# A change to a kernel

A Trainium2 kernel in raw Bass. Each change is traced through the code before it is run; then its result is given, and at the end why.

## The inputs

From the reference program:

~~~python
D_MODEL = 1024
BATCH = 1
SEQ = 256
DEPTH = 1
DEC_BATCH = 8
DEC_SEQ = 1
PAST_LEN = 256
PAGE_SIZE = 128
HEAD_DIM = 64
N_HEADS = D_MODEL // HEAD_DIM
ATTN_WIDTH = N_HEADS * HEAD_DIM
ROT_DIM = HEAD_DIM // 4
ROPE_THETA = 500000.0
MOBA_BLOCK = 256
MOBA_TOPK = 3
Q_CHUNK = 64
SSM_HEAD_DIM = 64
SSM_WIDTH = D_MODEL
SSM_HEADS = SSM_WIDTH // SSM_HEAD_DIM
SSM_GROUPS = 2
D_STATE = 128
CONV_W = 4
SSD_CHUNK = 128
CONV_DIM = SSM_WIDTH + 2 * SSM_GROUPS * D_STATE
MIX_WIDTH = ATTN_WIDTH + SSM_WIDTH
IN_COLS = 3 * ATTN_WIDTH + SSM_WIDTH + CONV_DIM + SSM_HEADS
PEER_HEADS = 8
PEER_NKEYS = 128
PEER_EXPERTS = PEER_NKEYS * PEER_NKEYS
PEER_QDIM = 256
PEER_TOPK = 16
PEER_CHUNK = 256
EPS = 1e-6
NEG_INF = -1e30
kernel_name = 'hybrid_moba_ssd_peer_step'
~~~

The reference program's inputs, by name, type and shape:

~~~text
x_prompt: float32 [1, 256, 1024]
x_sample: float32 [8, 1, 1024]
cache_k: float32 [1, 20, 128, 16, 64]
cache_v: float32 [1, 20, 128, 16, 64]
page_table: int32 [8, 2]
state_conv: float32 [1, 8, 3, 1536]
state_ssm: float32 [1, 8, 16, 64, 128]
g_mix: float32 [1, 1024]
w_in: float32 [1, 1024, 5648]
conv_w: float32 [1, 4, 1536]
conv_b: float32 [1, 1536]
dt_bias: float32 [1, 16]
a_log: float32 [1, 16]
d_skip: float32 [1, 16]
g_attn: float32 [1, 1024]
g_ssd: float32 [1, 1024]
w_out: float32 [1, 2048, 1024]
g_ffn: float32 [1, 1024]
peer_wq: float32 [1, 1024, 2048]
peer_keys: float32 [1, 8, 2, 128, 128]
peer_u: float32 [1, 16384, 1024]
peer_v: float32 [1, 16384, 1024]
g_final: float32 [1024]
~~~

## The kernel

This version passes the check below. Parts that the changes do not touch are left out, as marked.

~~~python
import math
from contextlib import ExitStack
import numpy as np
import concourse.bass as bass
from concourse import mybir
ALU = mybir.AluOpType
ACT = mybir.ActivationFunctionType
F32 = mybir.dt.float32
F32R = mybir.dt.float32r
BF16 = mybir.dt.bfloat16
U32 = mybir.dt.uint32
I32 = mybir.dt.int32
AX_X = mybir.AxisListType.X
P = 128
D = 1024
KD = D // P
TP = 256
NB = 8
NT = TP + NB
TT = TP // P
TILES = TT + 1
HD = 64
NH = 16
PAST = 256
PAGE = 128
NPG = PAST // PAGE
ROT = HD // 4
GROUPS = 2
CONV_W = 4
CONV_CH = 12
X0, Z0 = 0, CONV_CH
Q0, K0, V0 = (Z0 + KD * n for n in (1, 2, 3))
B0, C0 = X0 + KD, X0 + KD + GROUPS
PROJ = 4 * KD + CONV_CH
MIXC = 2 * KD
PH = 8
NKEY = 128
TOPK = 16
RING = 4
HS, NS = 4, 6
SIDE, SPAN = 4, 32
NQ = NB // SIDE
SLOTS, KU, VU = 3, KD, 2 * NPG * NQ
WIN = 2 * NH - 2
N_IN, N_OUT, N_Q = PROJ, KD * MIXC // KD, 2 * PH
EPS = 1e-6
SCALE = HD ** -0.5
# ... lines 48 to 52 left out
HL = 4
# ... lines 54 to 63 left out
C_ID, C_ONE, C_IOTA, C_LAST, C_ROPS, C_AM, C_CM = np.cumsum([0, P, P, P, NT, NT, 3 * P]).tolist()
# ... lines 65 to 69 left out
(P_GMIX, P_CW, P_CB, P_DSK, P_GAT, P_GSSD, P_GFFN, P_GFIN, P_DTB, P_ALOG) = np.cumsum(
    [0, KD, CONV_CH * CONV_W, CONV_CH, KD, KD, KD, KD, KD, 1]).tolist()
P_ALL = P_ALOG + 1
# ... lines 73 to 76 left out
    half = ROT // 2
# ... lines 78 to 99 left out
def build(nc, t):
    ctx = ExitStack()
    with ctx:
        def sb(name, shape, dt=F32, where=ctx):
            return where.enter_context(nc.sbuf_tensor(name, shape, dt))
        def ps(name, where, shape=(P, 512)):
            return where.enter_context(nc.psum_tensor(name, list(shape), F32))
        stage_sems = []
        def sem(name):
            stage_sems.append(nc.alloc_semaphore(name=name))
            return stage_sems[-1]
        def lasting(name):
            return nc.alloc_semaphore(name=name)
# ... lines 113 to 117 left out
        par = sb("par", [P, P_ALL])
# ... lines 119 to 123 left out
        ones = cst[:, C_ONE:C_ONE + P]
        iota = cst[:, C_IOTA:C_IOTA + P]
        ring_full = [lasting(f"ring_full{s}") for s in range(RING)]
        ring_used = [lasting(f"ring_used{s}") for s in range(RING)]
        def chain(eng, name):
            s, n = sem(name), [0]
            def link(*ins):
                for x in ins:
                    x.then_inc(s, 1)
                n[0] += len(ins)
                eng.wait_ge(s, n[0])
# ... lines 135 to 137 left out
            def link(*ins):
                for x in ins:
                    x.then_inc(s, 1)
                n[0] += len(ins)
                eng.wait_ge(s, base + n[0])
# ... lines 143 to 151 left out
        mix = sb("mix", [P, MIXC, NT], where=st)
        with ExitStack() as early:
            proj = sb("proj", [P, PROJ, NT], where=early)
# ... lines 155 to 162 left out
        xn = sb("xn", [P, KD, NT], where=st)
# ... lines 164 to 174 left out
        with ExitStack() as early:
            ssd = sb("ssd", [P, 2 * TT * GROUPS * P + 4 * TP + 8 * P], where=early)
# ... lines 177 to 184 left out
        pick = sb("pick", [P, KD, NH], where=st)
        qk6 = sb("qk6", [P, KD, NB], where=st)
        s6 = sb("s6", [P, 8, NQ], where=st)
        fe = sb("fe", [P, 2, NB], where=st)
        o6 = sb("o6", [P, KD, NB], where=st)
        ptab = sb("ptab", [1, NB * NPG], I32, where=st)
        def part(flat, at, *shape):
            n = math.prod(shape)
            names = "abcde"[:len(shape)]
            flat = flat[:, at:at + n]
            if len(shape) == 1:
                return flat
            return flat.rearrange(f"p ({' '.join(names)}) -> p {' '.join(names)}", **dict(zip(names[1:], shape[1:])))
        wide = bcb[:].rearrange("p a g b n -> p (a g b n)")
# ... lines 199 to 205 stand in the diff
        brow = part(room[0:NB], NS * D - 2 * GROUPS * P, 2 * GROUPS, P)
        cv = part(room, spot, 2, TP)
        old_s = part(room, spot + 2 * TP, CONV_CH, NB, CONV_W - 1)
        spot += 2 * TP + CONV_CH * NB * (CONV_W - 1)
        conv_s = part(room, spot, CONV_CH, NB, CONV_W)
        cs4 = part(room, spot + CONV_CH * NB * CONV_W, CONV_CH, NB, CONV_W)
        cvs = part(room, spot + 2 * CONV_CH * NB * CONV_W, CONV_CH, NB)
        dtw = part(att[0:NH], 0, 6, NT)
        tmp = part(att, 0, 2, NT)
# ... lines 215 to 217 left out
        rr = part(att, 2 * NT + TP, 4, NT)
        cb, btok = part(ssd, 0, TT, GROUPS, P), part(ssd, 4 * P, TT, GROUPS, P)
        dec, wgt, xtok = part(ssd, 8 * P, 2, TP), part(ssd, 12 * P, 2, TP), part(ssd, 16 * P, TT, P)
        eb, cs, xw = part(ssd, 18 * P, 2, P), part(ssd, 20 * P, 2, P), part(ssd, 22 * P, TT, P)
        flat5, flatp, flath = (x[:].rearrange(f"p {n} -> p ({n})") for x, n in ((u5, "b n"), (up, "b n"), (hs, "s b n")))
        sel6 = part(wide, KD * NT, KD, P)
        q6w = part(rstd[:].rearrange("p a n -> p (a n)"), 0, 2, NB, WIN)
# ... lines 225 to 231 stand in the diff
                return mixr[:, k]
            return mixs[:, k - KD // 2] if KD // 2 <= k < KD else mixr[:, MIXC + k if k < KD else MIXC + k - KD // 2]
        pj = [ps(f"pj{i}", st) for i in range(2)]
# ... lines 235 to 241 stand in the diff
            outs[0] += n
            return eng.dma_start(dst, src).then_inc(out_done, 16)
        x_in = [sem(f"x_in{n}") for n in range(4)]
        (cst_in, par_in, wdt_in, cmx_in, sel_in, old_in, ptab_in) = map(sem, (
            "cst_in", "par_in", "wdt_in", "cmx_in", "sel_in", "old_in", "ptab_in"))
        squared, summed, var1, root1, normed, pj_copied = map(sem, ("squared", "summed", "var1", "root1", "normed", "pj_copied"))
        dt_ready, dt_a, dt_b, dt_c, dt_d, dec_in, dd_exp, te_in, te_out, acs_ready, tok_ready, tok_copied = map(sem, (
            "dt_ready", "dt_a", "dt_b", "dt_c", "dt_d", "dec_in", "dd_exp", "te_in", "te_out", "acs_ready", "tok_ready",
            "tok_copied"))
        conv_done, silu_done, convs_done, silus_done, cb_ready, cb_copied, dd_done, dds_done, xdt_done, bc_ready, bc_copied, bc_kept, bc_in = map(
            sem, ("conv_done", "silu_done", "convs_done", "silus_done", "cb_ready", "cb_copied", "dd_done", "dds_done",
                  "xdt_done", "bc_ready", "bc_copied", "bc_kept", "bc_in"))
        hs_full = [sem(f"hs_full{s}") for s in range(HS)]
        hs_out = [sem(f"hs_out{s}") for s in range(HS)]
        decayed, fed, st_done, ys_done = map(sem, ("decayed", "fed", "st_done", "ys_done"))
        acs_kept, bcx_in, x_turned, x_copied, xw_ready, d_ready, eb_ready, e_ready, w_ready, hb_ready, h0_copied, h1_done, y_ready, y_done = map(
            sem, ("acs_kept", "bcx_in", "x_turned", "x_copied", "xw_ready", "d_ready", "eb_ready", "e_ready", "w_ready", "hb_ready",
                  "h0_copied", "h1_done", "y_ready", "y_done"))
        sw_free, qk_ready, s_ready, maxed, expd, p_ready, p_turned, pt_copied, o_ready, o_copied = map(sem, (
# ... lines 261 to 267 stand in the diff
             "pt6_ready", "pts_ready", "cleared6", "diffs6", "rates6", "fe_ready", "spread6", "v6_ready", "v6_masked", "att_s"))
        pre_s, pre_p, pre_l, pre1, xg_done, early_out = map(sem, ("pre_s", "pre_p", "pre_l", "pre1", "xg_done", "early_out"))
        sums_read, o_hi, o_lo, o_used, mix_hi, mix_lo = map(sem, (
            "sums_read", "out_hi", "out_lo", "out_used", "mix_hi", "mix_lo"))
        raw_o = ring[:].rearrange("p s k n -> p (s k n)").rearrange("p (r n) -> p r n", r=RAW)
        (z_done, gated, sq_s, sum_s, var_s, root_s, mixed_s, sq_p, sum_p, var_p, root_p, mixed_p, sq_l, sum_l, var_l, root_l,
         mixed_l, res_done) = map(sem, (
# ... lines 275 to 278 left out
        with nc.Block() as block:
            @block.sync
            def _(sp):
                for n in range(4):
                    sp.dma_start(res[:, 2 * n:2 * n + 2], t["x"][:, 2 * n:2 * n + 2]).then_inc(x_in[n], 16)
                def tile(i):
                    s = i % RING
                    sp.wait_ge(ring_used[s], i // RING + 1)
                    sp.dma_start(ring[:, s], t["w_ring"][i].rearrange("p (a b) -> p a b", a=KD)).then_inc(ring_full[s], 16)
                def state(c):
                    s = c % HS
                    if c >= HS:
                        sp.wait_ge(hs_out[s], 16 * (c // HS))
                        sp.wait_ge(ys_done, c - HS + 1)
                    sp.dma_start(hs[:, s], t["state_ssm"][:, c]).then_inc(hs_full[s], 16)
                def state_out(c):
                    sp.wait_ge(st_done, c + 1)
# ... lines 296 to 298 left out
                def keys(u, samples=range(SIDE)):
                    cc, q, s = u // NQ, u % NQ, u % SLOTS
                    if u >= SLOTS:
                        sp.wait_ge(unit_used, u - SLOTS + 1)
                    for j in samples:
                        for g in range(NPG):
                            at = page_of(q * SIDE + j, g)
                            sp.dma_start(key_slots[:, s, j, g].rearrange("p c n -> p (c n)"),
                                         t["cache_k"][bass.ds(at, 1)].rearrange("a p n -> p (a n)")[:, 2 * cc * P:2 * (cc + 1) * P]
# ... lines 308 to 324 stand in the diff
                        sp.dma_start(ptab[:], t["page_table"]).then_inc(ptab_in, 16)
                        sp.dma_start(sel, t["sel"]).then_inc(sel_in, 16)
                    if 4 <= i < 4 + HS:
                        state(i - 4)
# ... lines 329 to 336 left out
                for c in range(KD):
                    for n in range(4):
# ... lines 339 to 345 left out
                        if c == 1:
                            if n == 0:
                                sp.wait_ge(ptab_in, 16)
                                sp.wait_ge(bc_kept, 16)
                                sp.wait_ge(silu_done, CONV_CH)
# ... lines 351 to 363 left out
                values(0)
                for i in range(N_IN, N_IN + RING):
                    tile(i)
                    if i == N_IN:
# ... lines 368 to 379 stand in the diff
                store(sp, t["v_out"], proj[:, V0:V0 + KD])
                sp.wait_ge(h1_done, KD)
                store(sp, t["ssm_p"], h1[:])
                for i in range(N_IN + RING, N_IN + N_OUT + RING):
                    sp.wait_ge(o_lo, 2 * (i - N_IN - RING) + 2)
                    sp.dma_start(ring[:, i % RING], t["w_ring"][i].rearrange("p (a b) -> p a b", a=KD)).then_inc(ring_full[i % RING], 16)
# ... lines 386 to 389 left out
            def _(pool):
# ... lines 391 to 395 left out
                for c in range(KD):
# ... lines 397 to 404 left out
                    pool.wait_ge(st_done, c)
# ... lines 406 to 409 left out
                    fed_in.then_inc(fed, 1)
                    pool.wait_ge(decayed, c + 1)
                    pool.wait_ge(fed, c + 1)
                    for h in range(HALF, NB + HALF, HALF):
# ... lines 414 to 420 stand in the diff
            @block.tensor
            def _(pe):
                opened(pe, *ring_used)
                def tile(i):
                    s = i % RING
                    pe.wait_ge(ring_full[s], 16 * (i // RING) + 16)
                    if i >= 2:
                        pe.wait_ge(pj_copied, i - 1)
# ... lines 429 to 434 left out
                    mm.then_inc(ring_used[s], 1)
# ... lines 436 to 442 left out
                nc.tensor.matmul(hd[0][:, 0:NT], ones, sq[:, 0], start=True, stop=True).then_inc(summed, 1)
# ... lines 444 to 447 left out
                def scores(c):
                    if c == 0:
                        pe.wait_ge(bc_copied, 1)
                    else:
                        pe.wait_ge(o_copied, 2 * c)
                    pe.wait_ge(pj_copied, CONV_CH + 4 * c + 3)
                    pe.wait_ge(qk_ready, 2 * c + 2)
# ... lines 455 to 468 left out
                def attend(c):
                    for n, (k, at) in enumerate(((0, 0), (0, P), (1, P))):
                        for j in range(2):
                            r = slice(j * HD, (j + 1) * HD)
                            if n == 0:
                                pe.wait_ge(pt_copied, 2 * c + j + 1)
# ... lines 475 to 535 left out
                def key_unit(u):
# ... lines 537 to 540 left out
                    pe.wait_ge(key_full[s], 16 * SIDE * NPG * (u // SLOTS + 1))
# ... lines 542 to 547 left out
                    mm.then_inc(unit_used, 1)
# ... lines 549 to 567 left out
                def turn_sample_probs():
                    pe.wait_ge(exp6, NQ)
                    pe.wait_ge(pj_copied, N_IN - 1)
                    for q in range(NQ):
                        for g in range(NPG):
                            mm = nc.tensor.transpose(pj[0][:, (q * NPG + g) * P:(q * NPG + g + 1) * P], p6[:, q, g * P:(g + 1) * P], ident)
                    mm.then_inc(pt6_ready, 1)
                def value_unit(n):
# ... lines 576 to 582 stand in the diff
                    mm.then_inc(unit_used, 1)
                pe.wait_ge(qk6_ready, 1)
                pe.wait_ge(picked, 2)
# ... lines 586 to 618 stand in the diff
                                pe.wait_ge(o_lo, n + 1)
                            for k in range(4):
                                mm = nc.tensor.matmul(out_bank[d][:, 0:NT], wo[:, n % HL, m, k * P:(k + 1) * P],
                                                      mix_half(x, half * KD + 4 * a + k),
                                                      start=(start and a + kind + k == 0), stop=(stop and a + kind + k == 6))
                        mm.then_inc(o_used, 1)
                def values(q):
                    pe.wait_ge(v6_masked, 2 * q + 2)
                    for c in range(KD):
                        at = c * NB + q * SIDE
                        mm = nc.tensor.matmul(hd[1][:, at:at + SIDE], v6[:, q, c * P:(c + 1) * P], row_of, start=True, stop=True)
                    mm.then_inc(v6_ready, 1)
                def spread_rates():
                    pe.wait_ge(fe_ready, 2 * NQ)
                    pe.wait_ge(sel6_in, 16 * SIDE)
                    for c in range(KD):
                        at = KD * NB + c * 2 * NB
                        mm = nc.tensor.matmul(hd[1][:, at:at + 2 * NB], sel6[:, c], fe[:].rearrange("p a b -> p (a b)"), start=True, stop=True)
                    mm.then_inc(spread6, 1)
                def late_sums():
                    pe.wait_ge(var_p, 1)
# ... lines 640 to 654 stand in the diff
                for d in range(6, KD):
                    if d == 6:
                        pe.wait_ge(att_s, 1)
                    else:
                        pe.wait_ge(var_l, 1)
                    out_half(N_IN + 2 * d, d, 1, True, False)
                    out_half(N_IN + 2 * d + 1, d, 0, False, True)
            @block.scalar
            def _(act):
                act.dma_start(par[:], t["par"]).then_inc(par_in, 16)
                act.dma_start(cst[:], t["cst"][:, 0:C_LAST]).then_inc(cst_in, 16)
                act.dma_start(wdt[:], t["w_dt"]).then_inc(wdt_in, 16)
                for n in range(4):
                    act.wait_ge(x_in[n], 16)
                    nc.scalar.activation(sq[:, 2 * n:2 * n + 2], res[:, 2 * n:2 * n + 2], ACT.Square).then_inc(squared, 1)
# ... lines 670 to 672 left out
                nc.scalar.activation(rstd[:, 0], rstd[:, 0], ACT.Sqrt).then_inc(root1, 1)
                def copy(i):
                    at = CT[i] if i < CONV_CH else (Q0, K0, V0, Z0)[(i - CONV_CH) % 4] + (i - CONV_CH) // 4
                    act.wait_ge(ring_used[i % RING], i // RING + 2)
                    nc.scalar.copy(proj[:, at, :], pj[i % 2][:, 0:NT]).then_inc(pj_copied, 1)
# ... lines 678 to 681 left out
                def silu_samples(n):
                    act.wait_ge(convs_done, n + 1)
                    a, b = ((KD, CONV_CH), (0, KD))[n]
                    nc.scalar.activation(proj[:, a:b, TP:NT], cvs[:, a:b], ACT.Silu).then_inc(silus_done, 1)
                def exps(c):
                    for j in range(2):
# ... lines 688 to 690 left out
                        nc.scalar.activation(sc[:, j, P:3 * P], sc[:, j, P:3 * P], ACT.Exp, bias=stat[:, j, 1:2],
                                             scale=SCALE, accum_out=stat[:, j, 3:4]).then_inc(expd, 1)
                def decays(c):
# ... lines 694 to 698 left out
                    for j in range(2):
                        nc.scalar.activation(dec[:, j], dec[:, j], ACT.Exp).then_inc(e_ready, 1)
                def probs_out(c):
                    for j in range(2):
                        act.wait_ge(p_turned, 2 * c + j + 1)
                        nc.scalar.copy(pt[:, j], hd[j][:, 0:3 * P]).then_inc(pt_copied, 1)
                def attended(c):
                    for j in range(2):
                        r = slice(j * HD, (j + 1) * HD)
                        act.wait_ge(o_ready, 2 * c + j + 1)
                        nc.scalar.copy(mix[r, c, 0:TP], hd[j][r, 0:TP]).then_inc(o_copied, 1)
                def copied_early(i):
                    act.wait_ge(early_out, i + 1)
                    act.sem_inc(pj_copied, 1)
                copied_early(0)
                act.wait_ge(dt_a, 1)
                nc.scalar.activation(dtw[:, 2], dtw[:, 1], ACT.Exp, scale=-1.0).then_inc(dt_b, 1)
                nc.scalar.activation(par[0:NH, P_ALOG:P_ALOG + 1], par[0:NH, P_ALOG:P_ALOG + 1], ACT.Exp).then_inc(dt_b, 1)
# ... lines 717 to 721 left out
                nc.scalar.activation(dd[:, 0], dd[:, 0], ACT.Exp).then_inc(dd_exp, 1)
                act.wait_ge(te_in, TT)
                nc.scalar.activation(dtw[:, 1, 0:TP], dtw[:, 0, 0:TP], ACT.Exp).then_inc(te_out, 1)
# ... lines 725 to 733 left out
                for i in range(6, CONV_CH):
                    if i == 8:
# ... lines 736 to 738 left out
                        nc.scalar.copy(brow.rearrange("b a n -> b (a n)"), hd[0][0:NB]).then_inc(bc_copied, 1)
# ... lines 740 to 750 left out
                def spread(c):
                    if c == 0:
                        act.wait_ge(zeroed, 1)
                    act.wait_ge(qk_ready, 2 * c + 1)
                    if c >= 2:
                        act.wait_ge(unit_used, NQ * (c // 2))
# ... lines 757 to 762 stand in the diff
                    copy(CONV_CH + 4 * c)
                    decays(c)
                    copy(CONV_CH + 4 * c + 1)
                    if c:
                        probs_out(c - 1)
                        spread(c - 1)
                    copy(CONV_CH + 4 * c + 2)
                    act.wait_ge(hb_ready, c + 1)
                    nc.scalar.copy(h0[:], xbp[:, TP:TP + P]).then_inc(h0_copied, 1)
                    if c:
                        attended(c - 1)
# ... lines 774 to 803 stand in the diff
                        act.wait_ge(ring_full[s], 16 * ((N_IN + n // 2) // RING) + 16)
# ... lines 805 to 814 stand in the diff
                out_high(HL, 6)
                act.wait_ge(att_s, 1)
                nc.scalar.activation(sq_att[:, :, TP:NT], mix[:, 0:KD, TP:NT], ACT.Square).then_inc(sq_l, 1)
                out_high(6, 11)
                act.wait_ge(var_l, 1)
                nc.scalar.activation(rr[:, 0, TP:NT], rr[:, 0, TP:NT], ACT.Sqrt).then_inc(root_l, 1)
                out_high(11, 12)
                act.wait_ge(mixed_l, 1)
                nc.scalar.copy(mixr[:, 0:KD, TP:NT], mix[:, 0:KD, TP:NT]).then_inc(mix_hi, 1)
                out_high(12, 2 * N_OUT)
            @block.vector
            def _(dve):
                own = sem("c_own")
                count = [0]
# ... lines 829 to 832 left out
                def link(*ins):
                    for x in ins:
                        n = mark(x)
                    dve.wait_ge(own, n)
                link(nc.vector.memset(pick[:], 0.0))
                for j in range(2):
                    nc.vector.memset(pick[j * HD:(j + 1) * HD].rearrange("p c h -> p (c h)")[:, j::NH + 2], 1.0).then_inc(picked, 1)
                dve.wait_ge(par_in, 16)
                for n in range(4):
                    dve.wait_ge(x_in[n], 16)
                    for k in (2 * n, 2 * n + 1):
                        nc.vector.tensor_scalar(xg[:, k], res[:, k], par[:, P_GMIX + k:P_GMIX + k + 1], None, ALU.mult).then_inc(xg_done, 1)
# ... lines 845 to 850 left out
                nc.vector.reciprocal(rstd[:, 0], rstd[:, 1]).then_inc(var1, 1)
                dve.wait_ge(root1, 1)
                def evict_early(i):
                    dve.wait_ge(ring_used[i], 2)
                    nc.vector.tensor_tensor(proj[:, CT[i]], pj[i][:, 0:NT], rstd[:, 0], ALU.mult).then_inc(early_out, 1)
                evict_early(0)
                def conv(i):
# ... lines 858 to 860 left out
                    dve.wait_ge(pj_copied, i + 1)
# ... lines 862 to 978 left out
                def ssd_out(c):
# ... lines 980 to 985 left out
                    ins.then_inc(y_done, 1)
                def sample_out(c):
                    g = c * GROUPS // KD
                    dve.wait_ge(st_done, c + 1)
# ... lines 990 to 992 left out
                    nc.vector.scalar_tensor_tensor(out=mix[:, c + KD, TP:NT], in0=proj[:, c + X0, TP:NT],
                                                   scalar=par[:, P_DSK + c:P_DSK + c + 1], in1=mix[:, c + KD, TP:NT],
                                                   op0=ALU.mult, op1=ALU.add).then_inc(ys_done, 1)
                def rope(c, n):
                    at = (Q0, K0)[n] + c
                    dve.wait_ge(pj_copied, CONV_CH + 4 * c + n + 1)
                    if c or n:
                        dve.wait_ge(qk_ready, 2 * c + n)
                    turned = mark(nc.vector.stream_shuffle(tmp[:, 1], proj[:, at, :], TURN))
                    nc.vector.tensor_tensor(tmp[:, 0], proj[:, at, :], rope_c, ALU.mult).then_inc(sw_free, 1)
                    dve.wait_ge(own, turned)
# ... lines 1004 to 1009 stand in the diff
                        dve.wait_ge(s_ready, 2 * c + j + 1)
                        at.append(mark(nc.vector.tensor_tensor(sc[:, j], hd[j][:, 0:3 * P], amask, ALU.add)))
                    for j in range(2):
                        dve.wait_ge(own, at[j])
                        link(nc.vector.tensor_reduce(stat[:, j, 0:1], sc[:, j, 0:P], AX_X, ALU.max),
                             nc.vector.tensor_reduce(stat[:, j, 1:2], sc[:, j, P:3 * P], AX_X, ALU.max))
                        nc.vector.tensor_scalar(stat[:, j, 0:2], stat[:, j, 0:2], -SCALE, None, ALU.mult).then_inc(maxed, 1)
                    for j in range(2):
                        nc.vector.tensor_copy(vtok[:, j], hd[j][:, 3 * P:4 * P])
                def normal(c):
                    for j in range(2):
                        dve.wait_ge(expd, 2 * c + j + 1)
                        link(nc.vector.reciprocal(stat[:, j, 4:6], stat[:, j, 2:4]))
                        nc.vector.tensor_scalar(sc[:, j, 0:P], sc[:, j, 0:P], stat[:, j, 4:5], None, ALU.mult)
                        nc.vector.tensor_scalar(sc[:, j, P:3 * P], sc[:, j, P:3 * P], stat[:, j, 5:6], None, ALU.mult
                                                ).then_inc(p_ready, 1)
                for c in range(KD):
# ... lines 1027 to 1030 left out
                    if c == 0:
                        dve.wait_ge(silus_done, 2)
                        dve.wait_ge(dds_done, 1)
                        nc.vector.tensor_tensor(xdt[:], proj[:, X0:X0 + KD, TP:NT], dds[:, :, 1], ALU.mult).then_inc(xdt_done, 1)
                    rope(c, 0)
# ... lines 1036 to 1067 stand in the diff
                    link(nc.vector.tensor_tensor(s6[:, 7], s6[:, 7], s6[:, 5], ALU.add))
                    link(nc.vector.reciprocal(s6[:, 7], s6[:, 7]))
                    link(*[nc.vector.tensor_tensor(s6[:, 4 + x], s6[:, 4 + x], s6[:, 7], ALU.mult) for x in range(2)])
                    for x in range(2):
# ... lines 1072 to 1110 stand in the diff
                    dve.wait_ge(unit_used, KU + 2 * NPG * (q + 1))
                    dve.wait_ge(hs_out[1 + q], 16 * (KD // HS))
                    for m, bank in enumerate(o6_bank[q]):
                        nc.vector.tensor_tensor(part(v6[:, q], m * 4 * P, NH // 2, HD), part(bank, 0, NH // 2, HD),
# ... lines 1115 to 1123 stand in the diff
                dve.wait_ge(v6_ready, NQ)
                link(nc.vector.tensor_tensor(o6[:], proj[:, V0:V0 + KD, TP:NT], fe6[:, :, 1], ALU.mult),
                     nc.vector.tensor_tensor(tmp6, part(hd[1], 0, KD, NB), fe6[:, :, 0], ALU.mult))
                nc.vector.tensor_tensor(mix[:, 0:KD, TP:NT], tmp6, o6[:], ALU.add).then_inc(att_s, 1)
                dve.wait_ge(sq_l, 1)
                nc.vector.tensor_reduce(rr[:, 3, 0:NB], sq_att[:, :, TP:NT].rearrange("p k b -> p b k"), AX_X, ALU.add).then_inc(pre_l, 1)
                dve.wait_ge(sum_l, 1)
                link(nc.vector.tensor_scalar(rr[:, 0, TP:NT], hd[0][:, 0:NB], 1.0 / D, EPS, ALU.mult, ALU.add))
                nc.vector.reciprocal(rr[:, 0, TP:NT], rr[:, 0, TP:NT]).then_inc(var_l, 1)
# ... lines 1133 to 1140 left out
                for n in (0, 1):
                    mix_low(5, n, lows[n], slice(TP, NT)).then_inc(mix_lo, 1)
                for d in range(KD):
                    i = 6 + d if d < 6 else 2 * d + 1
                    dve.wait_ge(o_used, 2 * i + 2)
                    nc.vector.tensor_tensor(res[:, d, :], res[:, d, :], out_bank[d][:, 0:NT], ALU.add).then_inc(res_done, 1)
# ... lines 1147 to 1152 left out
        with ExitStack() as s8:
# ... lines 1154 to 1184 left out
            xn = view(KD, NT)
# ... lines 1186 to 1206 left out
            bank = [ps(f"bank{i}", s8) for i in range(8)]
# ... lines 1208 to 1235 left out
            with nc.Block() as block:
# ... lines 1237 to 1634 left out
                def _(dve):
# ... lines 1636 to 1783 left out
                    def scale(k, rows, n, out):
# ... lines 1785 to 1824 left out
def kernel(**inputs):
# ... lines 1826 to 1828 left out
    n_pool = x["cache_k"].shape[1]
# ... lines 1830 to 1839 left out
    par = np.zeros((P, P_ALL), np.float32)
    for at, v in ((P_GMIX, col(x["g_mix"][0])), (P_CB, col(x["conv_b"][0])), (P_DSK, col(np.repeat(x["d_skip"][0], HD))),
                  (P_GAT, col(x["g_attn"][0])), (P_GSSD, col(x["g_ssd"][0])), (P_GFFN, col(x["g_ffn"][0])),
                  (P_GFIN, col(x["g_final"])),
                  (P_CW, x["conv_w"][0].T.reshape(CONV_CH, P, CONV_W).transpose(1, 0, 2).reshape(P, -1))):
# ... lines 1845 to 1891 left out
~~~

## The check

Each version is built for the chip and then run in the instruction-level simulator with its race detector on. The run must end, and the outputs must be finite and agree with the reference within bounds. A version can fail by a data race, a semaphore race, a deadlock, NaN or inf, wrong values, a read of memory that it has not written, or a refusal by the build. The simulator fills memory that was never written with NaN and refuses most reads of bytes that still belong to an earlier tile.

## Change 1, to the kernel above

~~~diff
--- before.py
+++ after.py
@@ -199,7 +199,6 @@
         sq, sel = part(wide, 0, KD, NT), part(wide[0:NH], KD * NT, KD, P)
         xg = mix[:, 0:KD]
         sq_att = part(wide, 0, KD, NT)
-        sq_ssd = xn
         key_slots = part(room, 0, SLOTS, SIDE, NPG, 2, P)
         val_slots = part(room, 0, SLOTS, SIDE, D // 2)
         spot = 0
@@ -225,7 +224,10 @@
         pt6, p6 = part(flath, 0, NQ, NPG, P), part(flath, NQ * NPG * P, NQ, PAST)
         v6 = part(flath, NB * P, NQ, D)
         val_homes = [val_slots[:, s] for s in range(SLOTS)] + [part(flath, NB * P, SIDE, D // 2)]
-        V_HOME = (2, 3, 0, 1, 2, 0, 1, 2)
+        val_homes.append(part(xn[:].rearrange("p k n -> p (k n)"), 0, SIDE, D // 2))
+        V_HOME = (2, 3, 4, 0, 1, 2, 4, 0)
+        sq0 = part(flatp, 0, 3, NT)
+        sq1 = part(ssd, 24 * P - 4 * NT, 4, NT)
         tmp6, fe6 = part(flath, 3 * NB * P, KD, NB), part(flath, 3 * NB * P + KD * NB, KD, 2, NB)
         def mix_half(x, k):
             if x == 0:
@@ -235,7 +237,8 @@
         hd = [ps(f"hd{i}", st) for i in range(2)]
         swb, bcp, xbp, yb = ps("swb", st), ps("bcp", st), ps("xbp", st), ps("yb", st)
         o6_bank = [(bcp, xbp), (swb, yb)]
-        out_bank = [pj[0], pj[1], yb, swb, xbp, bcp, hd[1], hd[0]]
+        out_bank = [pj[0], pj[1], bcp, xbp, swb, yb, hd[1], hd[0]]
+        OWN = 0
         out_done = lasting("out_done")
         outs = [0]
         def store(eng, dst, src, n=1):
@@ -261,7 +264,7 @@
             "sw_free", "qk_ready", "s_ready", "maxed", "expd", "p_ready", "p_turned", "pt_copied", "o_ready",
             "o_copied"))
         key_full = [sem(f"key_full{s}") for s in range(SLOTS)]
-        val_full = [sem(f"val_full{s}") for s in range(SLOTS + 1)]
+        val_full = [sem(f"val_full{n}") for n in range(VU)]
         (unit_used, picked, zeroed, q_spread, qk6_ready, own_ready, own_copied, max6, exp6, sel6_in, pt6_ready, pts_ready, cleared6, diffs6, rates6, fe_ready, spread6,
          v6_ready, v6_masked, att_s) = map(sem, (
              "unit_used", "picked", "zeroed", "q_spread", "qk6_ready", "own_ready", "own_copied", "max6", "exp6", "sel6_in",
@@ -308,17 +311,19 @@
                                          ).then_inc(key_full[s], 16)
                 def values(n):
                     q, m, g = n // (2 * NPG), n // NPG % 2, n % NPG
-                    if V_HOME[n] == SLOTS:
+                    if n == 1:
                         sp.wait_ge(ys_done, KD - 1)
                         for s in (1, 2):
                             sp.wait_ge(hs_out[s], 16 * (KD // HS))
+                    elif n == 2:
+                        sp.wait_ge(pj_copied, N_IN)
                     else:
-                        sp.wait_ge(unit_used, (KU - 2, 0, KU - 1, KU, KU + 1, KU + 3, KU + 4, KU + 5)[n])
+                        sp.wait_ge(unit_used, {0: KU - 2, 5: KU + 1, 7: KU + 4}[n])
                     for j in range(SIDE):
                         at = page_of(q * SIDE + j, g)
                         sp.dma_start(val_homes[V_HOME[n]][:, j],
                                      t["cache_v"][bass.ds(at, 1)].rearrange("a p n -> p (a n)")[:, m * 4 * P:(m + 1) * 4 * P]
-                                     ).then_inc(val_full[V_HOME[n]], 16)
+                                     ).then_inc(val_full[n], 16)
                 for i in range(CONV_CH):
                     tile(i)
                     if i == 3:
@@ -368,12 +373,11 @@
                         values(1)
                         state_out(KD - 1)
                 values(2)
-                values(3)
                 sp.wait_ge(ys_done, KD)
                 for j in range(SIDE):
                     sp.dma_start(sel6[j * SPAN:j * SPAN + NH], t["sel"]).then_inc(sel6_in, 16)
-                for n in range(4, VU):
-                    values(n)
+                values(5)
+                values(7)
                 sp.wait_ge(qk_ready, 2 * KD)
                 store(sp, t["k_out"], proj[:, K0:K0 + KD])
                 sp.wait_ge(pj_copied, N_IN)
@@ -414,7 +418,21 @@
                         b = slice(h - HALF, h)
                         sums = nc.gpsimd.tensor_tensor(hs[:, s, b], hs[:, s, b], up[:, b], ALU.add)
                     sums.then_inc(st_done, 1)
+                def values(n):
+                    q, m, g = n // (2 * NPG), n // NPG % 2, n % NPG
+                    pool.wait_ge(unit_used, {3: KU - 1, 4: KU, 6: KU + 3}[n])
+                    for j in range(SIDE):
+                        b = q * SIDE + j
+                        at = pool.value_load(ptab[0:1, b * NPG + g:b * NPG + g + 1], min_val=0, max_val=t["n_pool"] - 1)
+                        pool.dma_start(val_homes[V_HOME[n]][:, j],
+                                       t["cache_v"][bass.ds(at, 1)].rearrange("a p n -> p (a n)")[:, m * 4 * P:(m + 1) * 4 * P]
+                                       ).then_inc(val_full[n], 16)
+                pool.wait_ge(ptab_in, 16)
+                values(3)
+                values(4)
                 for n in range(2 * N_OUT):
+                    if n == 2:
+                        values(6)
                     pool.wait_ge(o_hi, n + 1)
                     nc.gpsimd.tensor_tensor(wo[:, n % HL, 1], raw_o[:, n % RAW], wo[:, n % HL, 0].bitcast(F32), ALU.subtract
                                             ).then_inc(o_lo, 1)
@@ -576,7 +594,7 @@
                     q, m, g = n // (2 * NPG), n // NPG % 2, n % NPG
                     if n == 0:
                         pe.wait_ge(pts_ready, 1)
-                    pe.wait_ge(val_full[V_HOME[n]], 16 * SIDE * (V_HOME[:n].count(V_HOME[n]) + 1))
+                    pe.wait_ge(val_full[n], 16 * SIDE)
                     for j in range(SIDE):
                         mm = nc.tensor.matmul(o6_bank[q][m][j * SPAN:j * SPAN + NH], pt6[:, q, g, j * SPAN:j * SPAN + NH],
                                               val_homes[V_HOME[n]][:, j], start=(g == 0), stop=(g == NPG - 1))
@@ -586,33 +604,29 @@
                 pe.wait_ge(pj_copied, N_IN)
                 for c in range(KD):
                     for j in range(SIDE):
-                        mm = nc.tensor.matmul(pj[1][j * SPAN:j * SPAN + NH, 0:NQ], pick[:, c], qk6[:, c, j::SIDE],
+                        mm = nc.tensor.matmul(pj[1][j * SPAN:j * SPAN + NH, OWN:OWN + NQ], pick[:, c], qk6[:, c, j::SIDE],
                                               start=(c == 0), stop=(c == KD - 1))
                 mm.then_inc(own_ready, 1)
                 turn_sample_probs()
+                pe.wait_ge(pre_s, 1)
+                pe.wait_ge(own_copied, 1)
+                nc.tensor.matmul(pj[1][:, 0:NT], ones, sq0[:, 0], start=True, stop=True).then_inc(sum_s, 1)
                 turn_probs(KD - 1)
                 pe.wait_ge(h1_done, KD)
                 value_unit(0)
                 value_unit(1)
                 attend(KD - 1)
                 value_unit(2)
+                pe.wait_ge(pre_s, 2)
+                nc.tensor.matmul(pj[0][:, 0:NT], ones, sq1[:, 0], start=True, stop=True).then_inc(sum_s, 1)
                 value_unit(3)
                 pe.wait_ge(y_done, KD)
                 value_unit(4)
-                pe.wait_ge(own_copied, 1)
-                pe.wait_ge(pre_s, 1)
-                for n in range(GROUPS):
-                    mm = nc.tensor.matmul(pj[n][:, 0:NT], ones, sq_ssd[:, 4 * n], start=True, stop=True)
-                mm.then_inc(sum_s, 1)
-                value_unit(5)
-                pe.wait_ge(o_copied, 2 * KD)
-                pe.wait_ge(pre_p, 1)
-                nc.tensor.matmul(hd[0][:, 0:TP], ones, sq_att[:, 0, 0:TP], start=True, stop=True).then_inc(sum_p, 1)
-                value_unit(6)
-                value_unit(7)
                 def out_half(i, d, half, start, stop):
                     for a in range(2):
                         n = 2 * (i - N_IN) + a
+                        if half:
+                            pe.wait_ge(mix_lo, a + 1)
                         pe.wait_ge(o_hi, n + 1)
                         for kind, (m, x) in enumerate(((0, 0), (0, 1), (1, 0))):
                             if m == 1:
@@ -640,15 +654,23 @@
                     pe.wait_ge(pre_l, 1)
                     nc.tensor.matmul(hd[0][:, 0:NB], ones, rr[:, 3, 0:NB], start=True, stop=True).then_inc(sum_l, 1)
                 pe.wait_ge(pj_copied, N_IN)
+                pe.wait_ge(sums_read, 2)
+                out_half(N_IN, 0, 1, True, False)
+                value_unit(5)
+                pe.wait_ge(o_copied, 2 * KD)
+                pe.wait_ge(pre_p, 1)
+                nc.tensor.matmul(hd[0][:, 0:TP], ones, sq_att[:, 0, 0:TP], start=True, stop=True).then_inc(sum_p, 1)
+                out_half(N_IN + 1, 1, 1, True, False)
+                value_unit(6)
                 values(0)
-                for d in range(6):
-                    pe.wait_ge(mix_lo, 2)
-                    if d == 4:
-                        late_sums()
-                    out_half(N_IN + d, d, 1, True, False)
-                    if d == 0:
-                        values(1)
-                        spread_rates()
+                out_half(N_IN + 2, 2, 1, True, False)
+                value_unit(7)
+                spread_rates()
+                out_half(N_IN + 3, 3, 1, True, False)
+                values(1)
+                out_half(N_IN + 4, 4, 1, True, False)
+                late_sums()
+                out_half(N_IN + 5, 5, 1, True, False)
                 pe.wait_ge(mix_lo, 6)
                 for d in range(6):
                     out_half(N_IN + 6 + d, d, 0, False, True)
@@ -757,6 +779,19 @@
                     for j in range(2):
                         r = slice(j * HD, (j + 1) * HD)
                         nc.scalar.copy(q6w[r, c % 2, :, NH - 2 + j], proj[r, Q0 + c, TP:NT]).then_inc(q_spread, 1)
+                def gates(n):
+                    act.wait_ge(pj_copied, CONV_CH + 16 * n + 16)
+                    k = slice(Z0 + 4 * n, Z0 + 4 * n + 4)
+                    nc.scalar.activation(proj[:, k], proj[:, k], ACT.Silu).then_inc(z_done, 1)
+                def squares(n):
+                    act.wait_ge(gated, n + 1)
+                    if n == 0:
+                        act.wait_ge(st_done, KD)
+                        nc.scalar.activation(sq0, mix[:, KD:KD + 3], ACT.Square)
+                        nc.scalar.activation(mix[:, KD - 1], mix[:, KD + 3], ACT.Square).then_inc(sq_s, 1)
+                    else:
+                        act.wait_ge(pre_s, 1)
+                        nc.scalar.activation(sq1, mix[:, KD + 4:MIXC], ACT.Square).then_inc(sq_s, 1)
                 for c in range(KD):
                     if c:
                         exps(c - 1)
@@ -774,30 +809,31 @@
                     if c == KD - 1:
                         spread(c)
                     copy(CONV_CH + 4 * c + 3)
+                    if c == KD - 3:
+                        gates(0)
+                    if c == KD - 2:
+                        squares(0)
                 def sample_exps(b):
                     act.wait_ge(hs_out[0], 16 * (KD // HS))
                     act.wait_ge(max6, 1)
                     nc.scalar.activation(p6[:, b], (swb, bcp)[b][:, 0:PAST], ACT.Exp, bias=s6[:, 1, b:b + 1], scale=SCALE,
                                          accum_out=s6[:, 2, b:b + 1]).then_inc(exp6, 1)
+                gates(1)
                 for b in range(NQ):
                     sample_exps(b)
                 exps(KD - 1)
-                act.wait_ge(pj_copied, N_IN)
-                nc.scalar.activation(proj[:, Z0:Z0 + KD], proj[:, Z0:Z0 + KD], ACT.Silu).then_inc(z_done, 1)
+                squares(1)
                 probs_out(KD - 1)
+                act.wait_ge(diffs6, 2)
+                nc.scalar.activation(s6[:, 4:6], s6[:, 4:6], ACT.Exp, scale=SCALE).then_inc(rates6, 1)
                 attended(KD - 1)
-                act.wait_ge(gated, 1)
-                act.wait_ge(ring_used[(N_IN - 1) % RING], (N_IN - 1) // RING + 2)
-                nc.scalar.activation(sq_ssd[:], mix[:, KD:MIXC], ACT.Square).then_inc(sq_s, 1)
+                act.wait_ge(var_s, 1)
+                nc.scalar.activation(tmp[:, 0], tmp[:, 0], ACT.Sqrt).then_inc(root_s, 1)
                 act.wait_ge(o_copied, 2 * KD)
                 act.wait_ge(ys_done, KD)
                 nc.scalar.activation(sq_att[:, :, 0:TP], mix[:, 0:KD, 0:TP], ACT.Square).then_inc(sq_p, 1)
-                act.wait_ge(diffs6, 2)
-                nc.scalar.activation(s6[:, 4:6], s6[:, 4:6], ACT.Exp, scale=SCALE).then_inc(rates6, 1)
-                act.wait_ge(var_s, 1)
-                nc.scalar.activation(rr[:, 1:3], rr[:, 1:3], ACT.Sqrt).then_inc(root_s, 1)
-                act.wait_ge(var_p, 1)
-                nc.scalar.activation(rr[:, 0, 0:TP], rr[:, 0, 0:TP], ACT.Sqrt).then_inc(root_p, 1)
+                act.wait_ge(var_s, 2)
+                nc.scalar.activation(tmp[:, 1], tmp[:, 1], ACT.Sqrt).then_inc(root_s, 1)
                 def out_high(first, end):
                     for n in range(first, end):
                         s = n // 2 % RING
@@ -805,10 +841,13 @@
                         if n >= HL:
                             act.wait_ge(o_used, n - HL + 1)
                         nc.scalar.copy(wo[:, n % HL, 0], raw_o[:, n % RAW]).then_inc(o_hi, 1)
+                out_high(0, 2)
                 for n in range(2):
                     act.wait_ge(mixed_s, 4 * n + 4)
                     nc.scalar.copy(mixr[:, KD + 4 * n:KD + 4 * n + 4], mix[:, KD + 4 * n:KD + 4 * n + 4]).then_inc(mix_hi, 1)
-                out_high(0, HL)
+                out_high(2, HL)
+                act.wait_ge(var_p, 1)
+                nc.scalar.activation(rr[:, 0, 0:TP], rr[:, 0, 0:TP], ACT.Sqrt).then_inc(root_p, 1)
                 for n in range(2):
                     act.wait_ge(mixed_p, 4 * n + 4)
                     nc.scalar.copy(mixr[:, 4 * n:4 * n + 4, 0:TP], mix[:, 4 * n:4 * n + 4, 0:TP]).then_inc(mix_hi, 1)
@@ -1004,6 +1043,12 @@
                     link(nc.vector.tensor_tensor(tmp[:, 1], tmp[:, 1], rope_s, ALU.mult))
                     dve.wait_ge(sw_free, 2 * c + n + 1)
                     nc.vector.tensor_tensor(proj[:, at, :], tmp[:, 0], tmp[:, 1], ALU.add).then_inc(qk_ready, 1)
+                def gate(n):
+                    dve.wait_ge(z_done, n + 1)
+                    dve.wait_ge(y_done, 4 * n + 4)
+                    dve.wait_ge(ys_done, 4 * n + 4)
+                    k = slice(KD + 4 * n, KD + 4 * n + 4)
+                    nc.vector.tensor_tensor(mix[:, k], mix[:, k], proj[:, Z0 + 4 * n:Z0 + 4 * n + 4], ALU.mult).then_inc(gated, 1)
                 def masked(c):
                     at = []
                     for j in range(2):
@@ -1036,32 +1081,37 @@
                     ssd_weights(c)
                     rope(c, 1)
                     ssd_state(c)
+                    if c == KD - 2:
+                        gate(0)
                     if c == KD - 1:
                         dve.wait_ge(qk_ready, 2 * KD)
                         nc.vector.tensor_tensor(qk6[:], proj[:, Q0:Q0 + KD, TP:NT], proj[:, K0:K0 + KD, TP:NT], ALU.mult
                                                 ).then_inc(qk6_ready, 1)
+                        dve.wait_ge(sq_s, 1)
+                        link(nc.vector.tensor_tensor(sq0[:, 0], sq0[:, 0], sq0[:, 1], ALU.add),
+                             nc.vector.tensor_tensor(sq0[:, 2], sq0[:, 2], mix[:, KD - 1], ALU.add))
+                        nc.vector.tensor_tensor(sq0[:, 0], sq0[:, 0], sq0[:, 2], ALU.add).then_inc(pre_s, 1)
                         sample_out(c)
                         dve.wait_ge(unit_used, KU)
                         link(*[nc.vector.tensor_reduce(s6[:, 0, q:q + 1], (swb, bcp)[q][:, 0:PAST], AX_X, ALU.max) for q in range(NQ)])
                         nc.vector.tensor_scalar(s6[:, 1], s6[:, 0], -SCALE, None, ALU.mult).then_inc(max6, 1)
                     ssd_out(c)
+                    if c == KD - 1:
+                        gate(1)
                     masked(c)
                 dve.wait_ge(own_ready, 1)
-                nc.vector.tensor_copy(s6[:, 3], pj[1][:, 0:NQ]).then_inc(own_copied, 1)
+                nc.vector.tensor_copy(s6[:, 3], pj[1][:, OWN:OWN + NQ]).then_inc(own_copied, 1)
                 dve.wait_ge(pt6_ready, 1)
                 dve.wait_ge(hs_out[0], 16 * (KD // HS))
                 nc.vector.tensor_copy(pt6.rearrange("p q g n -> p (q g n)"), pj[0][:, 0:NQ * PAST]).then_inc(pts_ready, 1)
-                normal(KD - 1)
-                dve.wait_ge(z_done, 1)
-                dve.wait_ge(y_done, KD)
-                dve.wait_ge(ys_done, KD)
-                nc.vector.tensor_tensor(mix[:, KD:MIXC], mix[:, KD:MIXC], proj[:, Z0:Z0 + KD], ALU.mult).then_inc(gated, 1)
                 def sample_rates():
                     dve.wait_ge(exp6, NQ)
                     dve.wait_ge(own_copied, 1)
                     link(nc.vector.tensor_tensor(s6[:, 6], s6[:, 0], s6[:, 3], ALU.max))
                     nc.vector.tensor_tensor(s6[:, 4], s6[:, 0], s6[:, 6], ALU.subtract).then_inc(diffs6, 1)
                     nc.vector.tensor_tensor(s6[:, 5], s6[:, 3], s6[:, 6], ALU.subtract).then_inc(diffs6, 1)
+                sample_rates()
+                normal(KD - 1)
                 def sample_factors():
                     dve.wait_ge(rates6, 1)
                     link(nc.vector.tensor_tensor(s6[:, 7], s6[:, 2], s6[:, 4], ALU.mult))
@@ -1072,39 +1122,29 @@
                         for q in range(NQ):
                             nc.vector.tensor_scalar(fe[:, x, q * SIDE:(q + 1) * SIDE], row_of, s6[:, 4 + x, q:q + 1], None, ALU.mult
                                                     ).then_inc(fe_ready, 1)
-                dve.wait_ge(sq_s, 1)
-                by_group = sq_ssd[:].rearrange("p (g k) n -> p g k n", g=GROUPS)
-                link(nc.vector.tensor_tensor(by_group[:, :, 0:2], by_group[:, :, 0:2], by_group[:, :, 2:4], ALU.add))
-                nc.vector.tensor_tensor(by_group[:, :, 0], by_group[:, :, 0], by_group[:, :, 1], ALU.add).then_inc(pre_s, 1)
-                dve.wait_ge(sq_p, 1)
-                for n in (4, 2):
-                    link(nc.vector.tensor_tensor(sq_att[:, 0:n, 0:TP], sq_att[:, 0:n, 0:TP], sq_att[:, n:2 * n, 0:TP], ALU.add))
-                nc.vector.tensor_tensor(sq_att[:, 0, 0:TP], sq_att[:, 0, 0:TP], sq_att[:, 1, 0:TP], ALU.add).then_inc(pre_p, 1)
-                sample_rates()
-                dve.wait_ge(sum_s, 1)
-                dve.wait_ge(pt_copied, 2 * KD)
-                dve.wait_ge(o_ready, 2 * KD)
-                for n, bank in enumerate(pj):
-                    nc.vector.tensor_scalar(rr[:, 1 + n], bank[:, 0:NT], GROUPS / D, EPS, ALU.mult, ALU.add).then_inc(sums_read, 1)
-                dve.wait_ge(sums_read, 2)
-                nc.vector.reciprocal(rr[:, 1:3], rr[:, 1:3]).then_inc(var_s, 1)
-                dve.wait_ge(sum_p, 1)
-                link(nc.vector.tensor_scalar(rr[:, 0, 0:TP], hd[0][:, 0:TP], 1.0 / D, EPS, ALU.mult, ALU.add))
-                nc.vector.reciprocal(rr[:, 0, 0:TP], rr[:, 0, 0:TP]).then_inc(var_p, 1)
-                dve.wait_ge(root_s, 1)
-                for k in range(KD):
-                    nc.vector.scalar_tensor_tensor(out=mix[:, KD + k], in0=mix[:, KD + k], scalar=par[:, P_GSSD + k:P_GSSD + k + 1],
-                                                   in1=rr[:, 1 + k * GROUPS // KD], op0=ALU.mult, op1=ALU.mult).then_inc(mixed_s, 1)
-                dve.wait_ge(root_p, 1)
-                for k in range(KD):
-                    nc.vector.scalar_tensor_tensor(out=mix[:, k, 0:TP], in0=mix[:, k, 0:TP], scalar=par[:, P_GAT + k:P_GAT + k + 1],
-                                                   in1=rr[:, 0, 0:TP], op0=ALU.mult, op1=ALU.mult).then_inc(mixed_p, 1)
+                def ssd_factor(n):
+                    dve.wait_ge(sum_s, n + 1)
+                    nc.vector.tensor_scalar(tmp[:, n], pj[1 - n][:, 0:NT], GROUPS / D, EPS, ALU.mult, ALU.add).then_inc(sums_read, 1)
+                    dve.wait_ge(sums_read, n + 1)
+                    nc.vector.reciprocal(tmp[:, n], tmp[:, n]).then_inc(var_s, 1)
+                def ssd_scaled(n):
+                    dve.wait_ge(root_s, n + 1)
+                    for k in range(4 * n, 4 * n + 4):
+                        nc.vector.scalar_tensor_tensor(out=mix[:, KD + k], in0=mix[:, KD + k], scalar=par[:, P_GSSD + k:P_GSSD + k + 1],
+                                                       in1=tmp[:, n], op0=ALU.mult, op1=ALU.mult).then_inc(mixed_s, 1)
+                dve.wait_ge(qk_ready, 2 * KD)
+                ssd_factor(0)
+                dve.wait_ge(sq_s, 2)
+                link(nc.vector.tensor_tensor(sq1[:, 0:2], sq1[:, 0:2], sq1[:, 2:4], ALU.add))
+                nc.vector.tensor_tensor(sq1[:, 0], sq1[:, 0], sq1[:, 1], ALU.add).then_inc(pre_s, 1)
+                ssd_factor(1)
+                ssd_scaled(0)
+                ssd_scaled(1)
                 def mix_low(at, n, to, cols):
                     dve.wait_ge(mix_hi, at)
                     k = slice(4 * n, 4 * n + 4)
                     return nc.vector.tensor_tensor(to[:, :, cols], mix[:, k, cols], mixr[:, k, cols].bitcast(F32), ALU.subtract)
                 lows = [mixr[:, MIXC:MIXC + 4], mixs, mixr[:, MIXC + 4:MIXC + 8], mixr[:, MIXC + 8:MIXC + 12]]
-                sample_factors()
                 for n in (2, 3):
                     mix_low(n - 1, n, lows[n], slice(0, NT)).then_inc(mix_lo, 1)
                 def values_kept(q):
@@ -1115,9 +1155,23 @@
                                                 head_of[:, m * NH // 2:(m + 1) * NH // 2].unsqueeze(2).broadcast_to([P, NH // 2, HD]),
                                                 ALU.mult).then_inc(v6_masked, 1)
                 values_kept(0)
+                dve.wait_ge(sq_p, 1)
+                for n in (4, 2):
+                    link(nc.vector.tensor_tensor(sq_att[:, 0:n, 0:TP], sq_att[:, 0:n, 0:TP], sq_att[:, n:2 * n, 0:TP], ALU.add))
+                nc.vector.tensor_tensor(sq_att[:, 0, 0:TP], sq_att[:, 0, 0:TP], sq_att[:, 1, 0:TP], ALU.add).then_inc(pre_p, 1)
+                dve.wait_ge(pt_copied, 2 * KD)
+                dve.wait_ge(o_ready, 2 * KD)
+                dve.wait_ge(sum_p, 1)
+                link(nc.vector.tensor_scalar(rr[:, 0, 0:TP], hd[0][:, 0:TP], 1.0 / D, EPS, ALU.mult, ALU.add))
+                nc.vector.reciprocal(rr[:, 0, 0:TP], rr[:, 0, 0:TP]).then_inc(var_p, 1)
+                sample_factors()
+                dve.wait_ge(root_p, 1)
+                for k in range(KD):
+                    nc.vector.scalar_tensor_tensor(out=mix[:, k, 0:TP], in0=mix[:, k, 0:TP], scalar=par[:, P_GAT + k:P_GAT + k + 1],
+                                                   in1=rr[:, 0, 0:TP], op0=ALU.mult, op1=ALU.mult).then_inc(mixed_p, 1)
+                values_kept(1)
                 for n in (0, 1):
                     mix_low(n + 3, n, lows[n], slice(0, TP)).then_inc(mix_lo, 1)
-                values_kept(1)
                 dve.wait_ge(spread6, 1)
                 dve.wait_ge(hs_out[3], 16 * (KD // HS))
                 link(nc.vector.tensor_copy(fe6, part(hd[1], KD * NB, KD, 2, NB)))
~~~

### Trace

1. Hunks in order.
- `sq_ssd = xn` goes. `val_homes` gains home 4 over `xn`. `V_HOME` becomes (2, 3, 4, 0, 1, 2, 4, 0). `sq0` lies in `flatp` and `sq1` in the tail of `ssd`.
- `out_bank` is reordered, and `OWN = 0` is added.
- `val_full` becomes one semaphore per value unit (VU = 8).
- SP keeps value loads 0, 1, 2, 5, 7; Pool issues 3, 4, 6.
- PE: the SSD sums move early into `pj[1]`, then `pj[0]`. `out_half` waits on `mix_lo` itself. The loop `for d in range(6)` is unrolled and interleaved with value units, `values` and `spread_rates`.
- ACT: `gates` and `squares` split by group; root factors go to `tmp`; `out_high(0, 2)` moves up.
- DVE: `gate(0)` and `gate(1)` move into the c loop, with `ssd_factor` and `ssd_scaled` after it; attention statistics and `values_kept` are reordered.

2. Sizes. Home 4 needs SIDE * 512 = 2048 words, and `xn` has 8 * 264 = 2112. `sq0` needs 792 words; `up` holds the per-sample update, indexed `up[:, b]` over NB samples, and its declaration is left out. `sq1` spans 2016 to 3072, and `ssd` has 1024 + 1024 + 1024 = 3072. All known extents fit.

3. Value loads: does each home become free first? Unit 2 writes `xn` after `pj_copied` reaches N_IN = 44, so every projection matmul that reads `xn` has been evicted. Unit 6 reuses `xn` after `unit_used` reaches KU + 3 = 11, meaning value units 0, 1, 2 are done. Unit 5 (home 2) waits for 9, after unit 0. Unit 7 (home 0) waits for 12, after unit 3. Home 3 waits for `hs_out[1]` and `hs_out[2]`. Each `val_full[n]` gets 4 increments of 16, and PE waits for `16 * SIDE` = 64. These counts agree.

4. Pool order. `values(3)` waits for 7 and `values(4)` for 8, both met by key units. Then n = 0 and 1 of the low parts, and at n = 2 `values(6)` waits for 11. PE passes value unit 2 before any `out_half`, so Pool is not held by work behind it.

5. Gates. `gates(0)` waits for `pj_copied` 28 at c = 5; copies through c = 3 give 12 + 16 = 28. `gates(1)` waits for 44 after the loop. `squares(0)` at c = 6 waits for `st_done` 8. Could that wait on ACT work of c = 7? The Pool lines 397 to 404 and 406 to 409 and part of the SP schedule are left out, so the printed lines do not settle it.

6. `mix[:, KD - 1]` is scratch for the fourth square. DVE reads it before `pre_s` 1, and `squares(1)` waits for `pre_s` 1 before ACT comes to `attended(KD - 1)`, which overwrites it. That order holds.

7. PSUM for the sums. `pj[1]` first holds the own scores; PE waits for `own_copied`. `pj[0]` holds the turned probabilities; `value_unit(0)` waits for `pts_ready`, earlier in the PE queue than the second sum. `out_half(N_IN, 0, 1, ...)` then needs `sums_read` 2. `bcp` and `xbp` become output banks after `values(0)`, which waits for `v6_masked` 2; `swb` and `yb` after `values(1)`, which waits for 4. The bank handovers are ordered.

8. Now the PE tail, walked by `o_hi`. `out_half` uses `n = 2 * (i - N_IN) + a` and `pe.wait_ge(o_hi, n + 1)`.
- `out_half(N_IN, ...)`: n = 0, 1, needs 1, 2.
- `out_half(N_IN + 1, ...)`: n = 2, 3, needs 3, 4.
- `values(0)`, then `out_half(N_IN + 2, ...)`: n = 4, 5, needs 5, 6.
- `value_unit(7)`, `spread_rates()`, then `out_half(N_IN + 3, ...)`: n = 6, 7, needs 7, 8.
- only after that, `values(1)`.

9. Who supplies `o_hi` 7? ACT's `out_high` increments it once per n. Calls: `out_high(0, 2)` gives 1, 2; `out_high(2, HL)` with HL = 4 gives 3, 4; `out_high(HL, 6)` gives 5, 6. The next ACT lines, unchanged, are `act.wait_ge(att_s, 1)`, the Square with `sq_l`, and then `out_high(6, 11)`. So the seventh increment stands behind `att_s`.

10. Who supplies `att_s`? DVE's last line of the sample sum, `tensor_tensor(mix[:, 0:KD, TP:NT], tmp6, o6[:], ALU.add).then_inc(att_s, 1)`. It stands after `dve.wait_ge(v6_ready, NQ)` with NQ = 8 // 4 = 2. `v6_ready` is incremented once per PE `values(q)`: `values(0)` gives 1, `values(1)` gives 2.

11. Could `values(1)` run ahead of the blocked `out_half`? `pe.wait_ge(o_hi, 7)` sits in the PE instruction stream before it. The Trainium skill's tensor-engine page says that only LDWEIGHTS may be pulled ahead and that MATMULs stay in program order; no reordering passes that semaphore wait. So PE waits for ACT (`o_hi` 7), ACT for DVE (`att_s`), and DVE for PE (`v6_ready` 2): a closed cycle.

12. Is the cycle real against the old order? Before, `values(1)` and `spread_rates()` followed d = 0, with n up to 1, so `att_s` came before the d = 3 wait for 7. The ACT split at 6 leaves only d = 0, 1, 2 free of `att_s`. The new order puts d = 3 in front of `values(1)`. No other printed line increments `o_hi`, `v6_ready` or `att_s`, and none of the three depends on input data.

13. Does anything earlier on the PE path stop it? `spread_rates` needs `fe_ready` 4, from `sample_factors`, which waits on `rates6`; ACT issues that before `attended(KD - 1)`, after `diffs6` 2 from `sample_rates`. `var_p` needs `sum_p`, issued after `value_unit(5)`, whose load waited for 9. `out_half(N_IN)` needs `mix_lo` 2, which DVE gives before `sq_p`. These close, so PE does reach d = 3.

14. A side question: after `spread6`, DVE copies from `hd[1]` while PE `values(1)` could write other columns of that bank. No printed line orders those two, but `values(1)` is never reached, because PE is already held at d = 3.

15. Weighing. The cycle of steps 8 to 11 holds on every schedule. The bank question of step 14 lies behind it, and the unseen Pool dependency of step 5 would also end as a hang. The forecast is that the run stops with PE at `o_hi` 7, ACT at `att_s` 1 and DVE at `v6_ready` 2.

Verdict before the run: it deadlocks (chance of passing: 3 in 100).

### Result

The version deadlocked.

~~~text
DeadlockException: Deadlock detected!
simulate(): machine quiescent with 48 timeline(s) still parked — deadlock:
  core 0 I-1538: parked on SemWait { wait: SyncWait { sync_type: semaphore, id: 226, ant_name: Some("out_lo"), wait_mode: sem_ge_imm, wait_value: Some(8), wait_reg: None }, receive_overhead_ns: 0 }
  core 0 I-1912: parked on SemWait { wait: SyncWait { sync_type: semaphore, id: 225, ant_name: Some("out_hi"), wait_mode: sem_ge_imm, wait_value: Some(7), wait_reg: None }, receive_overhead_ns: 35 }
  core 0 I-3094: parked on SemWait { wait: SyncWait { sync_type: semaphore, id: 225, ant_name: Some("out_hi"), wait_mode: sem_ge_imm, wait_value: Some(7), wait_reg: None }, receive_overhead_ns: 29 }
[cut]
~~~

## Trying a fix

Steps 8 to 11 found it. Both `out_hi` 7 waits await ACT's seventh increment, and `out_lo` 8 is SP's wait behind it; ACT's `att_s` wait is likely in the cut. The repair moves `values(1)` before d = 3 and, for step 14, before `spread_rates()`.

~~~diff
--- before.py
+++ after.py
@@ -666,7 +666,7 @@
                 out_half(N_IN + 2, 2, 1, True, False)
                 value_unit(7)
+                values(1)
                 spread_rates()
                 out_half(N_IN + 3, 3, 1, True, False)
-                values(1)
                 out_half(N_IN + 4, 4, 1, True, False)
                 late_sums()
~~~

`values(1)` needs `v6_masked` 4, which DVE gives after `value_unit(7)` and `root_p`, neither behind d = 3. Then `v6_ready` 2 and `spread6` give `att_s`, and ACT supplies `o_hi` 7 to 11; `late_sums` precedes the wait for 12. The `hd[1]` copy now follows both writes. The remaining risk is a race among left-out buffer placements that the hang hid. Chance of passing: 84 in 100.

The patched version passed the check.

The pass confirms that `values(1)` ahead of d = 3 breaks the cycle. It does not test `values(1)` placed ahead of d = 3 but after `spread_rates()`, where no printed wait would hold PE's writes to `hd[1]` back until DVE's copy, so the need for that guard is read from the code only. The patched version was not run on a chip. The patch cures the fault and keeps the rest of the interleaving. PE now waits for `v6_masked` 4 before d = 3. For d = 3 that removes no possible overlap, since d = 3 needs `att_s`, which DVE gives only after `values_kept(1)`.

## Why change 1 failed

A wait can be met only if no increment that it needs stands, in any engine's queue, behind work that follows that same wait; steps 8 to 11 show the rule broken. In the earlier kernel the same ACT split at 6 was harmless, because `values(1)` and `spread_rates()` followed d = 0.

A chip would hang too (not run): the Trainium skill's page on debugging hangs names an unsatisfiable set of semaphore waits as a cause.

The trace in hindsight. The forecast was right, and steps 8 to 11 decided it.

Step 5 left a Pool and SP dependency open on left-out lines. The parks at `out_hi` 7 show that `squares(0)` did not hold the run, since ACT had gone on to six `out_high` copies.

Step 14 is false where it says that no printed line orders the two. DVE finishes its copy from `hd[1]` before it gives `att_s`, ACT gives `o_hi` 7 only after `att_s`, and PE waits for `o_hi` 7 before `values(1)`. The hazard would arise if `values(1)` moved ahead of d = 3 and stayed after `spread_rates()`. In the patched version `spread_rates()` follows `values(1)`, so PE's value sums are queued before `spread6` lets DVE read `hd[1]`.

To carry over. When PE work is interleaved in a new order, take each wait that now stands ahead of other work, find the increment that it needs in the other engine's queue, and follow every wait in front of that increment back to see whether one needs PE work now placed later.
